# A change to a kernel

A Trainium2 kernel in raw Bass. Each change is traced through the code before it is run; then its result is given, and at the end why.

## The inputs

From the reference program:

~~~python
D_MODEL = 1024
BATCH = 1
SEQ = 256
DEPTH = 2
CHUNK = 64
N_A = DEPTH // 2
N_B = DEPTH - N_A
EPS = 1e-6
POOL_WINDOWS = (2, 4, 8, 16)
N_POOL = len(POOL_WINDOWS)
POOL_GD = D_MODEL // N_POOL
N_HEADS = 8
QK_NOPE = 128
QK_ROPE = 64
V_DIM = 128
Q_RANK = 384
KV_RANK = 256
ROPE_THETA = 10000.0
ATTN_SCALE = 1.0 / math.sqrt(QK_NOPE + QK_ROPE)
Q_BLOCK = 128
N_GROUPS = 4
EXPERTS_PER_GROUP = 8
N_EXPERTS = N_GROUPS * EXPERTS_PER_GROUP
TOP_K = 2
D_EXPERT = 512
ROW_BLOCK = 256
RMS_EPS = 1e-6
D_FF = 2816
DA_HEADS = 4
DA_HEAD_DIM = 64
DA_V_DIM = 2 * DA_HEAD_DIM
DA_WIDTH = DA_HEADS * DA_V_DIM
ML_HEADS = 4
ML_QK_DIM = 64
ML_V_DIM = 128
ML_WIDTH = ML_HEADS * ML_V_DIM
ML_CONV = 4
ML_QK_COLS = 2 * ML_HEADS * ML_QK_DIM
MIX_WIDTH = DA_WIDTH + ML_WIDTH
COLS = (DA_HEADS * 2 * DA_HEAD_DIM, DA_HEADS * 2 * DA_HEAD_DIM, DA_WIDTH,
        ML_QK_COLS, ML_WIDTH, ML_WIDTH, 2 * ML_HEADS)
SPLIT_IDX = tuple(int(s) for s in np.cumsum(COLS)[:-1])
def setup_inputs(seed=0):
    out = dict(first_inputs(seed))
    for name, value in second_inputs(seed + 1).items():
        if name != "x":
            out[name + "_2"] = value
    return out
def setup_inputs(seed=0):
    import zlib
    import numpy as np
    out = dict(_drawn_inputs(seed))
    spreads = {}
    factors = {'kv_norm': 5.195, 'q_norm': 8.0, 'router_group_b': 5.728, 'ml_conv_b_2': 7.256}
    for name, (base, spread) in spreads.items():
        noise = np.random.default_rng([zlib.crc32(name.encode()), seed]).standard_normal(out[name].shape)
        drawn = base * np.exp(spread * noise) if base else spread * noise
        out[name] = __import__('jax').numpy.asarray(drawn.astype(out[name].dtype))
    for name, factor in factors.items():
        out[name] = (out[name] * factor).astype(out[name].dtype)
    return out
~~~

## The kernel

This version passes the check below. Parts that the changes do not touch are left out, as marked.

~~~python
import math
from contextlib import ExitStack
import numpy as np
import concourse.bass as bass
from concourse import mybir
F32 = mybir.dt.float32
F32R = mybir.dt.float32r
U32 = mybir.dt.uint32
ALU = mybir.AluOpType
ACT = mybir.ActivationFunctionType
AX = mybir.AxisListType
EPS = 1e-6
# ... lines 13 to 22 left out
for _n, _w in [("pool_norm", 8), ("kv_in", 8), ("attn", 8), ("ffn0", 8), ("ffn1", 8),
# ... lines 24 to 51 left out
HEADS = [("q", 0), ("q", 1), ("k", 0), ("k", 1), ("q", 2), ("q", 3), ("k", 2), ("k", 3)]
# ... lines 53 to 72 left out
def slabs_of(W):
# ... lines 74 to 81 left out
    for u, (a, n) in enumerate(SHAPES):
# ... lines 83 to 114 left out
def build(nc, W):
    with ExitStack() as ctx:
        top = [(nc.sbuf_base + 63) // 64 * 64]
        place = {}
        def sb(name, shape, dt=F32, at=None):
            size = int(np.prod(shape[1:])) * 4
            off = top[0] if at is None else at
            if at is None:
# ... lines 123 to 127 left out
        RING = sb("RING", [128, HOME, SLOT])
        X = sb("X", [128, 2, 1024])
        XS = sb("XS", [128, 2, 1024])
        HT = sb("HT", [128, 8, 256])
        CS = sb("CS", [128, NCST])
# ... lines 133 to 135 left out
        JK = sb("JK", [128, 1024])
# ... lines 137 to 140 left out
        FLAG = sb("FLAG", [128, 2], U32)
        SPLIT = sb("SPLIT", [128, HOME, 2, 2048], F32R, at=place["RING"])
        HTH = sb("HTH", [128, 2, 8, 128], F32R, at=place["HT"])
        HTL = sb("HTL", [128, 2, 8, 128], F32R, at=place["XS"])
# ... lines 145 to 149 left out
        PS = ctx.enter_context(nc.psum_tensor("PS", [128, 8, 512], F32))
# ... lines 151 to 159 left out
        s_tp, s_hth, s_htl = sem("s_tp"), sem("s_hth"), sem("s_htl")
        s_hi, s_lo, s_unit = sem("s_hi"), sem("s_lo"), sem("s_unit")
        s_pg, s_pht, s_po = sem("s_pg"), sem("s_pht"), sem("s_po")
        (s_hd, s_hc, s_lg, s_lt, s_lb, s_nm, s_sg, s_dd, s_ee, s_pick, s_cnt, s_most, s_S, s_G, s_flag) = (
            sem(n) for n in ("s_hd", "s_hc", "s_lg", "s_lt", "s_lb", "s_nm", "s_sg", "s_dd", "s_ee", "s_pick", "s_cnt",
                             "s_most", "s_S", "s_G", "s_flag"))
# ... lines 166 to 171 left out
        (s_kh, s_kl, s_lsq, s_lrs, s_latv, s_lata, s_latp, s_mo) = (
            sem(n) for n in ("s_kh", "s_kl", "s_lsq", "s_lrs", "s_latv", "s_lata", "s_latp", "s_mo"))
# ... lines 174 to 188 left out
        def ve(name):
            o, w = VEC[name]
            return VE[:, o:o + w]
# ... lines 192 to 216 left out
        def al(n, of=None):
            w[0] += n
            assert w[0] <= 13440, w[0]
            return (WK if of is None else of)[:, w[0] - n:w[0]]
        mo.S = al(2048).rearrange("p (b n) -> p b n", b=2)
# ... lines 222 to 241 left out
        ml = Area()
        w[0] = 0
        ml.HKH = al(2048, WR).rearrange("p (h n) -> p h n", h=8)
        ml.QN = WK[:, 0:2048].rearrange("p (h n) -> p h n", h=8)
        ml.HKL = al(2048, WR).rearrange("p (h n) -> p h n", h=8)
        ml.KN = WK[:, 2048:4096].rearrange("p (h n) -> p h n", h=8)
        ml.V = al(2048).rearrange("p (b n) -> p b n", b=2)
        ml.QR = al(1024).rearrange("p (h n) -> p h n", h=4)
        ml.CKH, ml.CKL = (al(512, WR).rearrange("p (c n) -> p c n", c=2) for _ in range(2))
        ml.CQH, ml.CQL = (al(768, WR).rearrange("p (c n) -> p c n", c=3) for _ in range(2))
        ml.KR = al(256)
        ml.PT = al(768).rearrange("p (k n) -> p k n", k=2)
        ml.TQ = al(512).rearrange("p (k n) -> p k n", k=2)
        ml.R2 = al(256)
        P0 = al(1280)
        ml.P = P0[:, 0:1152].rearrange("p (k n) -> p k n", k=3)
        ml.CKX = P0[:, 0:512].rearrange("p (b n) -> p b n", b=2)
        ml.CQX = P0[:, 512:1280].rearrange("p (b n) -> p b n", b=2)
# ... lines 260 to 301 left out
        def pair(v):
            return v.rearrange("p (b n) -> p b n", b=2)
        def load_slab(sp, name):
            s, _, before = RINGS[name]
            if before is not None:
                sp.wait_ge(*freed(before))
            width = slabs[name].shape[1]
            dst = RING[:, s, 2048:2048 + width] if name[0] == "unit" else slot_view(s)[:, 0:width]
            sp.dma_start(dst, slabs[name]).then_inc(s_slot[s], 16)
        def overflow_loads(sp, l):
# ... lines 312 to 314 left out
            for i in range(64):
# ... lines 316 to 320 left out
                for dst, src in ((wg, W["w_gate"]), (wu, W["w_up"])):
                    sp.dma_start(dst.rearrange("p (c n) -> p c n", c=8),
                                 src[l, e].rearrange("p (c n) -> p c n", c=8)[:, :, 256 * hf:256 * hf + 256]
# ... lines 324 to 328 left out
        def sync_program(sp):
# ... lines 330 to 334 left out
            for stage in STAGES:
                for i, name in enumerate(slabs_in(stage)):
# ... lines 337 to 340 left out
                if stage == "pool":
                    for n, dst in (("pool_b", RB[:, 0, :]), ("pool_scale", RB[:, 1, :]), ("r0", RR[:, 0:36]),
                                   ("r1", RR[:, 36:72]), ("final", RB[:, 2, :])):
                        sp.dma_start(dst, row_of(n)).then_inc(s_first, 16)
                if stage[:3] == "moe":
                    l = int(stage[3])
                    sp.wait_ge(s_flag, l + 1)
                    over = sp.value_load(FLAG[0:1, l:l + 1], min_val=0, max_val=1)
                    with sp.If(over > 0):
# ... lines 350 to 356 left out
        def pool_program(po):
# ... lines 358 to 366 left out
            def norm(n, b):
                inverse_rms(SM[:, 2 + b:3 + b], SM[:, b:b + 1], 1024, (s_sq, 2 * n + b + 1), 1.0, s_rs)
            for n, stage in enumerate(STAGES[0:5]):
                for b in range(2):
                    norm(n, b)
# ... lines 372 to 374 left out
            for b in range(2):
                norm(5, b)
            for j, stage in enumerate(SECOND):
# ... lines 378 to 383 left out
                for b in range(2):
                    inverse_rms(SM[:, 6 + b:7 + b], SM[:, 4 + b:5 + b], 1024, (s_psq, 2 * j + b + 1),
                                post_place(stage)[2], s_prs)
                    if j + 1 < len(SECOND):
                        norm(6 + j, b)
# ... lines 389 to 418 left out
        def pe_turn(pe, stage, src, rows_done, then):
            base, ident = turn_base(stage), CS[0:128, 0:128]
            for b in range(2):
                rows_done(b)
                if b:
                    for j in range(4):
                        pe.transpose(PS[:, j, 128:256], src(1, 2 * j), ident)
                        pe.transpose(PS[:, j, 384:512], src(1, 2 * j + 1), ident).then_inc(s_tp, 1)
# ... lines 427 to 429 left out
                else:
                    for c in range(8):
                        pe.transpose(PS[:, c // 2, (c % 2) * 256:(c % 2) * 256 + 128], src(0, c), ident)
# ... lines 433 to 439 left out
        def pe_moe(pe, l):
            n, stage = 1 + 2 * l, f"moe{l}"
            ident = CS[0:128, 0:128]
            rw = ve(f"rw{l}").rearrange("p (c n) -> p c n", c=8)
# ... lines 444 to 480 left out
            def gate_up(e):
# ... lines 482 to 485 left out
                for z, name in enumerate(("gate", "up")):
# ... lines 487 to 524 left out
                            f = m * z + c
                            for q in range(4):
                                t = pe.matmul(PS[32 * q:32 * q + 32, 0 if pb else 2, 0:256],
                                              mo.HE[:, pb, 32 * f:32 * f + 32], v[:, c, 256 * q:256 * q + 256],
                                              start=f == 0, stop=f == 3)
                    t.then_inc(s_dn, 1)
            def combine(g):
                if g == 0:
                    pe.wait_ge(s_flag, l + 1)
                pe.wait_ge(s_ya, 8 * l + g + 1)
                pe.wait_ge(s_yd, 8 * l + g + 1)
                pe.wait_ge(s_gt, 8 * l + g + 1)
                if g == 7:
                    pe.wait_ge(s_yqa, 4 * l + 4)
                    pe.wait_ge(s_yqd, 4 * l + 4)
                for b in range(2):
                    for h in range(2):
                        if b and g < 7:
                            pe.wait_ge(*added(l, g, 0, h))
                        elif b == 0 and g:
                            pe.wait_ge(*added(l, g - 1, 1, h))
# ... lines 546 to 551 stand in the diff
                    gate_up(e)
                    if e % 4 == 0:
                        gate_rows(e // 4)
                if e:
                    down(e - 1)
# ... lines 557 to 563 stand in the diff
            return 0 if g == 7 and b else 6
        def added(l, g, b, h):
            if g == 7 and h == 1:
                return s_x, 2 * (1 + 2 * l) + b + 1
            return s_cx, 30 * l + (4 * g + 2 * b + h + 1 if g < 7 else 29 + b)
        def pe_overflow(pe, l):
            pe.wait_ge(s_gt, 8 * l + 8)
            pe.wait_ge(s_ya, 8 * l + 8)
            pe.wait_ge(s_x, 2 * (1 + 2 * l) + 2)
            for i in range(64):
                e, hf = divmod(i, 2)
                k = i % 2
                wg, wu, wd = (mo.BUF[k][:, 2048 * z:2048 * z + 2048] for z in range(3))
                pe.wait_ge(o_ld[l][k], 48 * (i // 2 + 1))
                views = [z.rearrange("p (c n) -> p c n", c=8) for z in (wg, wu)]
                dv = wd.rearrange("p (c n) -> p c n", c=2)
                for f in range(2):
                    if i:
                        pe.wait_ge(o_hf[l], 2 * i + f - 1)
                    for z in range(2):
                        for c in range(8):
# ... lines 585 to 589 left out
                    pe.wait_ge(o_x[l], 2 * e)
                for f in range(2):
                    for b in range(2):
                        for h in range(2):
                            t = pe.matmul(PS[:, 4 + 2 * b + h, :], mo.HFO[:, f, b * 128:b * 128 + 128],
                                          dv[:, f, h * 512:h * 512 + 512], start=f == 0 and hf == 0,
                                          stop=f == 1 and hf == 1)
                t.then_inc(o_dn[l], 1)
            pe.wait_ge(o_silu[l], 128)
            pe.wait_ge(o_x[l], 64)
        def pe_mla(pe):
            n, ident = 2, CS[0:128, 0:128]
            for b in range(2):
                xs_done(pe, n)(b)
                for c in range(8):
                    t = pe.transpose(PS[:, c // 2, (c % 2) * 256 + b * 128:(c % 2) * 256 + b * 128 + 128], xs_chunk(b, c),
                                     ident)
                    if b and c % 2:
                        t.then_inc(s_tp, 1)
            hi, lo = unit_pair(0)
            pe.wait_ge(s_lo, 1)
# ... lines 611 to 617 stand in the diff
            t.then_inc(s_unit, 1)
            hi, lo = unit_pair(1)
            pe.wait_ge(s_lo, 2)
            for c in range(8):
                t = three(pe, PS[:, 5, 0:256], (hi[:, c, :], lo[:, c, :]), (ml.HKH[:, c, :], ml.HKL[:, c, :]), c == 0, c == 7)
            t.then_inc(s_unit, 1)
            for j in range(2):
                hi, lo = unit_pair(2 + j)
                pe.wait_ge(s_lo, 3 + j)
                for cc in range(4):
                    c = 4 * j + cc
                    if c == 6:
                        pe.wait_ge(s_lata, 1)
                        pe.matmul(PS[:, 5, 256:512], cs("swap"), ml.TQ[:, 0, :], start=True, stop=True).then_inc(s_latp, 1)
                        pe.wait_ge(s_latv, 2)
                        for k in range(2):
                            for b in range(2):
                                t = pe.transpose(PS[:, 0, k * 256 + b * 128:k * 256 + b * 128 + 128],
# ... lines 636 to 642 stand in the diff
                                  (hi[:, cc, :], lo[:, cc, :]), c == 0, c == 7)
                t.then_inc(s_unit, 1)
            hi, lo = unit_pair(4)
            pe.wait_ge(s_lo, 5)
            pe.wait_ge(s_latv, 5)
            for h in range(8):
                bk = 4 + h // 2
                if h % 2 == 0:
                    pe.wait_ge(s_latv, (2, 3, 7, 7)[h // 2])
                for c in range(2):
                    t = three(pe, PS[:, bk, (h % 2) * 256:(h % 2) * 256 + 256],
                              (hi[:, c, h * 128:h * 128 + 128], lo[:, c, h * 128:h * 128 + 128]),
                              (ml.CKH[:, c, :], ml.CKL[:, c, :]), c == 0, c == 1)
                if h % 2:
                    t.then_inc(s_latp if h < 7 else s_unit, 1)
            for c in range(3):
                for b in range(2):
                    t = pe.transpose(PS[:, 1 + c // 2, (c % 2) * 256 + b * 128:(c % 2) * 256 + b * 128 + 128],
                                     ml.CQX[:, b, c * 128:c * 128 + 128], ident)
            t.then_inc(s_latp, 1)
            hi, lo = unit_pair(5)
# ... lines 664 to 737 left out
            def out(s, blocks=(0, 1), half=None, done=None):
                hi, lo = unit_pair(10 + s)
                pe.wait_ge(s_lo, 11 + s)
                for c in range(2):
# ... lines 742 to 745 left out
                    for b in blocks:
                        for h in range(2):
                            t = three(pe, PS[:, 4 + 2 * b + h, :],
                                      (HTH[:, b, f, :], HTL[:, b, f, :]),
                                      (hi[:, c, h * 512:h * 512 + 512], lo[:, c, h * 512:h * 512 + 512]), f == 0, f == 7)
                t.then_inc(s_unit if done is None else done, 1)
# ... lines 752 to 779 left out
        def pe_block(pe, stage, b):
# ... lines 781 to 783 left out
            for c in range(8):
                t = pe.transpose(PS[:, 4 + c // 2, (c % 2) * 128:(c % 2) * 128 + 128], xs_chunk(b, c), CS[0:128, 0:128])
                if c % 2:
                    t.then_inc(s_tp, 1)
        def pe_rows(pe, stage, b):
            j, u0 = SECOND.index(stage), UNIT[stage]
            for i in range(4):
                hi, lo = unit_pair(u0 + i)
                pe.wait_ge(s_lo, u0 + i + 1)
                for cc in range(4):
# ... lines 794 to 798 left out
                    t = three(pe, PS[:, 2 * b + i // 2, :], (HTH[:, b, c, :], HTL[:, b, c, :]), (hi[:, cc, :], lo[:, cc, :]),
# ... lines 800 to 804 left out
        def both(c):
            return HTH[:, :, c, :], HTL[:, :, c, :]
        def pe_ffn(pe, stage, after):
# ... lines 808 to 817 left out
            for fp in range(2, 11):
                for z in range(2):
# ... lines 820 to 822 left out
                    for fq in range(2):
# ... lines 824 to 828 left out
                        for c in range(8):
                            t = three(pe, pair(PS[:, 4 + f % 4, z * 256:z * 256 + 256]),
# ... lines 831 to 857 left out
        def pe_mix(pe, stage, after):
# ... lines 859 to 862 left out
            def gates():
                pe.wait_ge(s_gwl, l + 1)
                for z in range(2):
                    for c in range(8):
                        o = 8 * c + 4 * z
                        t = three(pe, pair(PS[0:4, 4, z * 256:z * 256 + 256]), (GWH[:, o:o + 4], GWL[:, o:o + 4]), both(c),
                                  c == 0, c == 7)
                t.then_inc(s_gp, 1)
            def column(h):
# ... lines 872 to 877 left out
                for c in range(8):
                    t = three(pe, pair(PS[:, HEAD_BANK[h], 0:256]), (hi[:, c, o:o + 128], lo[:, c, o:o + 128]), both(c),
                              c == 0, c == 7)
                t.then_inc(s_unit if h % 2 else s_mc, 1)
            def head(i):
# ... lines 883 to 887 left out
                for c in range(8):
                    t = three(pe, pair(PS[:, HEAD_BANK[i % 4], 0:256]), (hi[:, c, o:o + 128], lo[:, c, o:o + 128]), both(c),
# ... lines 890 to 962 left out
            def last_rows(u, b):
# ... lines 964 to 967 left out
                for cc in range(4):
                    c = 4 * (u - u0 - 10) + cc
                    t = three(pe, PS[:, 2 + b, :], (HTH[:, b, c, :], HTL[:, b, c, :]), (hi[:, cc, :], lo[:, cc, :]),
# ... lines 971 to 973 left out
            def turn_heads(src, bank):
                for i in range(4):
                    for b in range(2):
                        t = pe.transpose(PS[:, bank + i // 2, (i % 2) * 256 + b * 128:(i % 2) * 256 + b * 128 + 128],
                                         src[:, b, i * 128:i * 128 + 128], ident)
                    if i % 2:
                        t.then_inc(s_yt, 1)
            def out(k, b, done=None, before=None):
                hi, lo = unit_pair(u0 + 12 + k)
                pe.wait_ge(s_lo, u0 + 13 + k)
                for c in range(2):
# ... lines 985 to 988 left out
                    for h in range(2):
                        t = three(pe, PS[:, 2 * b + h, :], (HTH[:, b, f, :], HTL[:, b, f, :]),
# ... lines 991 to 1052 left out
        def tensor_program(pe):
# ... lines 1054 to 1059 left out
            for j, stage in enumerate(SECOND):
                after = (lambda: pe_block(pe, SECOND[j + 1], 0)) if j + 1 < len(SECOND) else None
                if stage[:3] == "ffn":
                    pe_ffn(pe, stage, after)
                else:
                    pe_mix(pe, stage, after)
        def scalar_program(ac):
            junk = [None]
            def square(src, total, done, view=None):
                if junk[0]:
                    ac.wait_ge(*junk[0])
                n = int(np.prod(src.shape[1:]))
                dst = JK[:, 0:n] if view is None else view
                ac.activation(dst, src, ACT.Square, accum_out=total).then_inc(done[0], 1)
                junk[0] = done
            def hi(u):
                ac.wait_ge(*landed(("unit", u)))
                ac.activation(unit_part(u, 0), loaded(u), ACT.Copy).then_inc(s_hi, 1)
            def x_ready(n, b):
                if n == 0:
                    ac.wait_ge(s_x_in[b], 16)
# ... lines 1081 to 1088 stand in the diff
                base, gain = turn_base(stage) + 4 * b, ve(f"ng{stage[3]}{dict(ffn0=0, mix=2, ffn1=4)[stage[0:3] + stage[4:]]}")
                for c in range(8):
                    if c % 2 == 0:
                        ac.wait_ge(s_tp, base + c // 2 + 1)
                    ac.activation(HTH[:, b, c, :], PS[:, 4 + c // 2, (c % 2) * 128:(c % 2) * 128 + 128], ACT.Copy,
                                  scale=gain[:, c:c + 1]).then_inc(s_hth, 1)
            def post(stage, b):
                j = SECOND.index(stage)
                ac.wait_ge(*((s_unit, end_unit(stage)) if b else (s_half, j + 1)))
                square(PS[:, 2 * b:2 * b + 2, :], SM[:, 4 + b:5 + b], (s_psq, 2 * j + b + 1),
                       JK[:, :].rearrange("p (a n) -> p a n", a=2))
            def boundary(before, stage):
                n, u0 = STAGES.index(stage), UNIT[stage]
                if before:
                    hi(u0)
                    hi(u0 + 1)
                    post(before, 0)
                norm(n, 0)
                hi(u0 + 2)
                halves(stage, 0)
                if before:
                    post(before, 1)
                hi(u0 + 3)
                norm(n, 1)
# ... lines 1113 to 1134 left out
            def moe(l):
                n = 1 + 2 * l
                base = turn_base(f"moe{l}")
                gain = ve(f"ffn{l}")
                for b in range(2):
                    norm(n, b)
                if l == 0:
                    ac.wait_ge(s_ve, 16)
                    ac.wait_ge(s_cs, 16)
                for j in (1, 3):
                    ac.wait_ge(s_tp, base + j + 1)
                    for c in (2 * j, 2 * j + 1):
                        ac.activation(HT[:, c, :], PS[:, j, (c % 2) * 256:(c % 2) * 256 + 256], ACT.Copy,
                                      scale=gain[:, c:c + 1]).then_inc(s_hc, 1)
                ac.wait_ge(s_nm, l + 1)
                for b in range(2):
                    ac.activation(SM[:, 16 + 4 * b:20 + 4 * b], mo.L[:, b, 0:4], ACT.Exp, bias=mo.NM[:, b:b + 1],
                                  accum_out=mo.SG[:, b:b + 1]).then_inc(s_sg, 1)
                ac.wait_ge(s_dd, l + 1)
                ac.activation(mo.EE, mo.DD, ACT.Exp).then_inc(s_ee, 1)
# ... lines 1155 to 1160 stand in the diff
                        if e >= 2:
                            ac.wait_ge(s_hg, 32 * l + e - 1)
                        ac.activation(mo.HG[:, pb, :], PS[:, pb, 0:128], ACT.Silu).then_inc(s_silu, 1)
                        if e % 4 == 0:
                            ac.wait_ge(s_grt, 8 * l + g + 1)
                            if g >= 2:
                                ac.wait_ge(s_cb, 32 * l + 4 * (g - 2) + 4)
                            ac.activation(mo.GT[:, g % 2, :], PS[:, 3, 0:256], ACT.Copy).then_inc(s_gt, 1)
                        if e == 8 and l == 1:
                            next_rows("ffn00")
                    if e and e < 32 and (e - 1) % 4 == 3:
                        g = (e - 1) // 4
                        ac.wait_ge(s_dn, 33 * l + e)
                        if g:
                            ac.wait_ge(s_cb, 32 * l + 4 * g)
                        ac.activation(mo.Y[:, 0:512], PS[:, 4, :], ACT.Copy).then_inc(s_ya, 1)
                    if e == 30:
                        ac.wait_ge(s_dn, 33 * l + 30)
                        ac.wait_ge(s_cb, 32 * l + 28)
                        ac.activation(mo.Y[0:64, 0:512], PS[0:64, 4, :], ACT.Copy).then_inc(s_ya, 1)
                    if e > 30:
                        ac.wait_ge(s_dn, 33 * l + (31 if e == 31 else 33))
                        for q in (0, 1):
# ... lines 1184 to 1191 stand in the diff
                    for i in range(64):
                        for f in range(2):
                            ac.wait_ge(o_up[l], 2 * i + f + 1)
                            if i:
                                ac.wait_ge(o_hf[l], 2 * i + f - 1)
                            ac.activation(mo.GS[:, f, :], PS[:, f, 0:256], ACT.Silu).then_inc(o_silu[l], 1)
                    ac.wait_ge(o_dn[l], 64)
# ... lines 1199 to 1217 stand in the diff
                for b in range(2):
                    square(PS[:, 4, b * 256:b * 256 + 256], SM[:, 8 + b:9 + b], (s_lsq, b + 1))
                ac.wait_ge(s_unit, 2)
                ac.activation(ml.TQ[:, 0, :], PS[:, 5, 0:256], ACT.Copy).then_inc(s_lata, 1)
                hi(5)
                ac.wait_ge(s_latp, 2)
                for c in range(2):
                    ac.activation(ml.CKH[:, c, :], PS[:, 0, 256 * c:256 * c + 256], ACT.Copy,
                                  scale=ve("kv_norm")[:, c:c + 1]).then_inc(s_lata, 1)
                hi(6)
                ac.wait_ge(s_unit, 4)
                for b in range(2):
                    square(PS[:, 6 + b, 0:384], SM[:, 10 + b:11 + b], (s_lsq, b + 3))
                ac.wait_ge(s_latp, 6)
                for c in range(3):
                    ac.activation(ml.CQH[:, c, :], PS[:, 1 + c // 2, (c % 2) * 256:(c % 2) * 256 + 256], ACT.Copy,
                                  scale=ve("q_norm")[:, c:c + 1]).then_inc(s_lata, 1)
                hi(7)
                for b in range(2):
                    for hf in range(2):
                        i = 2 * b + hf
                        ac.wait_ge(*((s_latp, 7 + i) if i < 3 else (s_unit, 6)))
                        ac.activation(ml.V[:, b, hf * 512:hf * 512 + 512], PS[:, 4 + i, :], ACT.Copy).then_inc(s_lata, 1)
                def q_nope(q):
                    for z in range(2):
                        h = 4 * q + 2 * z
                        ac.wait_ge(*((s_unit, 7 + 2 * q) if z else (s_latp, 10 + 2 * q)))
                        ac.activation(ml.QN[:, h:h + 2, :], PS[:, 4 + z, :].rearrange("p (h n) -> p h n", h=2),
                                      ACT.Copy).then_inc(s_lata, 1)
                def q_rope(r):
# ... lines 1248 to 1253 left out
                    ac.activation(ml.TQ[:, k, :], PS[:, 6 + k, 0:256], ACT.Copy).then_inc(s_tq, 1)
                def scores(h):
# ... lines 1256 to 1258 left out
                    for i, (a, z) in enumerate(((0, 128), (128, 384))):
                        ac.activation(p[:, a:z], p[:, a:z], ACT.Exp, bias=m[:, i:i + 1],
                                      accum_out=s[:, i:i + 1]).then_inc(s_ex, 1)
                def turn(h):
# ... lines 1263 to 1265 left out
                    ac.activation(ml.PT[:, h % 2, :], PS[:, 2, 0:384], ACT.Copy).then_inc(s_ptc, 1)
                def values(h):
                    ac.wait_ge(s_pv, h + 1)
                    ac.activation(HTH[:, :, h, :], pair(PS[:, 3, 0:256]), ACT.Copy).then_inc(s_oh, 1)
# ... lines 1270 to 1291 left out
            def ffn(stage):
# ... lines 1293 to 1301 left out
                for b in range(2):
                    ac.wait_ge(s_vt, 2 * i + b + 1)
                    ac.activation(HFH[:, 0:4, b * 128:b * 128 + 128], PS[:, 2 * b, :].rearrange("p (f n) -> p f n", f=4),
                                  ACT.Copy).then_inc(s_hfh, 1)
                def gated(f):
# ... lines 1307 to 1312 left out
                    ac.activation(HFH[:, f, :], ff.VV[:, f % 2, :], ACT.Copy).then_inc(s_hfh, 1)
# ... lines 1314 to 1324 left out
            def mix(stage):
                l, j = int(stage[3]), SECOND.index(stage)
                u0 = UNIT[stage]
                def head(i):
# ... lines 1329 to 1331 left out
                    ac.activation(mx.TQ[:, i % 2, :], PS[:, HEAD_BANK[i % 4], 0:256], ACT.Copy).then_inc(s_tq, 1)
                def column(h):
                    ac.wait_ge(*((s_unit, u0 + 5 + h // 2) if h % 2 else (s_mc, 2 * l + h // 2 + 1)))
                    ac.activation(mx.QK[:, h, 3:259], PS[:, HEAD_BANK[h], 0:256], ACT.Copy).then_inc(s_qkc, 1)
                def scores(h):
                    ac.wait_ge(s_mx, 16 + 16 * l + 4 * h + 4)
                    for d in range(2):
                        p, q = mx.P[:, h % 2, d, :], 4 * (h % 2) + 2 * d
                        m, s = SM[:, 32 + q:34 + q], SM[:, 40 + q:42 + q]
                        for i, (a, z) in enumerate(((0, 128), (128, 384))):
                            ac.activation(p[:, a:z], p[:, a:z], ACT.Exp, bias=m[:, i:i + 1],
                                          accum_out=s[:, i:i + 1]).then_inc(s_ex, 1)
                def probs(h):
# ... lines 1345 to 1347 left out
                    for i, (a, z) in enumerate(((0, 128), (128, 384))):
                        ac.activation(mx.P[:, h % 2, 1, a:z], mx.P[:, h % 2, 1, a:z], ACT.Copy,
                                      scale=s[:, 2 + i:3 + i]).then_inc(s_mp1, 1)
                def weights(h):
# ... lines 1352 to 1354 left out
                    ac.activation(mx.AT[:, h % 2, :], PS[:, 7, 0:384], ACT.Copy).then_inc(s_ptc, 1)
                def outs(h):
                    ac.wait_ge(s_pv, 8 + 4 * l + h + 1)
                    ac.activation(mx.YD[:, :, h * 128:h * 128 + 128], pair(PS[:, 4, 0:256]), ACT.Copy).then_inc(s_yd0, 1)
# ... lines 1359 to 1362 left out
                def turned(c, bank):
                    if c % 2 == 0:
                        ac.wait_ge(s_yt, 4 * l + {4: 1, 6: 2, 0: 3, 2: 4}[c])
                    ac.activation(HTH[:, :, c, :], pair(PS[:, bank, (c % 2) * 256:(c % 2) * 256 + 256]), ACT.Copy,
                                  scale=ve(f"yg{l}")[:, c:c + 1]).then_inc(s_oh, 1)
# ... lines 1368 to 1375 left out
                ac.activation(GWH[:, :], ve(f"gw{l}"), ACT.Copy).then_inc(s_gwh, 1)
                for b in range(2):
                    ac.wait_ge(*((s_unit, u0 + 2) if b else (s_r0, 2 * j + 1)))
                    ac.activation(mx.DV[:, b, :], PS[:, 2 * b, :], ACT.Copy).then_inc(s_dv, 1)
                    hi(u0 + 5 + 2 * b)
                    ac.wait_ge(*((s_unit, u0 + 4) if b else (s_r0, 2 * j + 2)))
                    ac.activation(mx.MV[:, b, :, 0:128], PS[:, 2 * b + 1, :].rearrange("p (h n) -> p h n", h=4),
                                  ACT.Copy).then_inc(s_mvc, 1)
# ... lines 1384 to 1388 left out
                ac.activation(mx.T5[0:4, :], mx.FC[0:4, :], ACT.Exp, scale=-1.0).then_inc(s_gx, 1)
# ... lines 1390 to 1394 left out
                ac.activation(mx.NEM[0:4, :], mx.NEM[0:4, :], ACT.Exp, scale=-1.0).then_inc(s_gx, 1)
# ... lines 1396 to 1448 left out
            for b in range(2):
                norm(0, b)
# ... lines 1451 to 1455 left out
            for b in range(2):
                norm(4, b)
            boundary(None, "ffn00")
            for j, stage in enumerate(SECOND):
# ... lines 1460 to 1468 left out
        def vector_program(dv):
# ... lines 1470 to 1472 left out
            def lo(u):
                dv.wait_ge(s_hi, u + 1)
                dv.tensor_tensor(unit_part(u, 1), loaded(u), unit_part(u, 0).bitcast(F32), ALU.subtract).then_inc(s_lo, 1)
# ... lines 1476 to 1478 left out
            def halves(stage, b):
                gain = ve(f"ng{stage[3]}{dict(ffn0=0, mix=2, ffn1=4)[stage[0:3] + stage[4:]]}")
                at = 16 * SECOND.index(stage) + 8 * b
                dv.wait_ge(s_tp, turn_base(stage) + 4 * b + 4)
                for c in range(8):
                    dv.wait_ge(s_hth, at + (c | 1) + 1)
                    dv.scalar_tensor_tensor(HTL[:, b, c, :], PS[:, 4 + c // 2, (c % 2) * 128:(c % 2) * 128 + 128],
                                            gain[:, c:c + 1], HTH[:, b, c, :].bitcast(F32), ALU.mult,
                                            ALU.subtract).then_inc(s_htl, 1)
# ... lines 1488 to 1511 left out
            def pool():
                gain = ve("pool_norm")
# ... lines 1514 to 1518 left out
                for g in range(4):
                    dv.wait_ge(s_pg, 2 * g + 2)
                    dv.tensor_tensor(HT[:, 2 * g:2 * g + 2, :], PS[:, g, :].rearrange("p (c n) -> p c n", c=2),
                                     gain[:, 2 * g:2 * g + 2].unsqueeze(2).to_broadcast([128, 2, 256]),
# ... lines 1523 to 1538 left out
            def route(l):
# ... lines 1540 to 1580 left out
                dv.tensor_tensor(mo.DD, mo.V8[:, :, 1], mo.V8[:, :, 0], ALU.subtract).then_inc(s_dd, 1)
# ... lines 1582 to 1615 left out
                dv.tensor_copy(FLAG[:, l:l + 1], SM[:, 192:193]).then_inc(s_flag, 1)
# ... lines 1617 to 1633 left out
            def moe(l):
                n, base = 1 + 2 * l, turn_base(f"moe{l}")
                gain = ve(f"ffn{l}")
                for b in range(2):
                    norm_tail(n, b)
                for j in (0, 2):
                    dv.wait_ge(s_tp, base + j + 1)
                    dv.tensor_tensor(HT[:, 2 * j:2 * j + 2, :], PS[:, j, :].rearrange("p (c n) -> p c n", c=2),
                                     gain[:, 2 * j:2 * j + 2].unsqueeze(2).to_broadcast([128, 2, 256]),
                                     ALU.mult).then_inc(s_hd, 1)
                route(l)
                def gathered(g):
                    for r in range(2):
                        dv.wait_ge(s_ga, 16 * l + 2 * g + r + 1)
                        if g >= 2:
                            dv.wait_ge(s_up, 32 * l + 4 * (g - 2) + 4)
                        dv.tensor_tensor(mo.XE[:, g % 2, 4 * r:4 * r + 4, :],
                                         PS[:, 2 + r, :].rearrange("p (c n) -> p c n", c=4),
                                         gain[:, 4 * r:4 * r + 4].unsqueeze(2).to_broadcast([128, 4, 128]),
                                         ALU.mult).then_inc(s_xe, 1)
                def add(g):
                    for b in range(2):
                        for h in range(2):
                            x = X[:, b, h * 512:h * 512 + 512]
# ... lines 1658 to 1663 stand in the diff
                            gathered(e // 4)
                        if e == 1:
                            gates(l, 1)
                        dv.wait_ge(s_silu, 32 * l + e + 1)
                        dv.tensor_tensor(mo.HG[:, 2 + pb, :], mo.HG[:, pb, :], PS[:, pb, 128:256],
                                         ALU.mult).then_inc(s_hg, 1)
                    if e:
                        d = e - 1
                        dv.wait_ge(s_ht, 32 * l + d + 1)
                        if d >= 2:
                            dv.wait_ge(s_dn, 33 * l + d - 1)
                        dv.tensor_copy(mo.HE[:, d % 2, :], PS[:, 3, 0:128]).then_inc(s_he, 1)
                        g = d // 4
                        if d % 4 == 3 and g < 7:
                            dv.wait_ge(s_dn, 33 * l + d + 1)
                            if g:
                                dv.wait_ge(s_cb, 32 * l + 4 * g)
                            dv.tensor_copy(mo.Y[:, 512:1024], PS[:, 5, :]).then_inc(s_yd, 1)
                        if d == 29:
                            dv.wait_ge(s_dn, 33 * l + 30)
                            dv.wait_ge(s_cb, 32 * l + 28)
                            dv.tensor_copy(mo.Y[0:64, 512:1024], PS[0:64, 5, :]).then_inc(s_yd, 1)
                        if d == 31:
                            for k in range(2):
                                dv.wait_ge(s_dn, 33 * l + (33 if k else 31))
                                for q in (2, 3):
                                    dv.tensor_copy(mo.Y[64 + 32 * k:96 + 32 * k, 256 * q:256 * q + 256],
                                                   PS[32 * q:32 * q + 32, 0 if k else 2, 0:256]).then_inc(s_yqd, 1)
# ... lines 1692 to 1699 stand in the diff
                dv.wait_ge(s_ya, 8 * l + 8)
                dv.wait_ge(s_x, 2 * (1 + 2 * l) + 2)
                for i in range(64):
                    e, hf = divmod(i, 2)
                    for f in range(2):
                        dv.wait_ge(o_silu[l], 2 * i + f + 1)
                        if i:
                            dv.wait_ge(o_dn[l], i)
                        dv.tensor_tensor(mo.HFO[:, f, :], mo.GS[:, f, :], PS[:, f, 256:512],
                                         ALU.mult).then_inc(o_hf[l], 1)
                    if hf:
                        for b in range(2):
                            x = X[:, b, :].rearrange("p (a n) -> p a n", a=2)
                            dv.wait_ge(o_dn[l], i + 1)
                            if e:
                                dv.wait_ge(o_x[l], 2 * e)
                            dv.scalar_tensor_tensor(x, PS[:, 4 + 2 * b:6 + 2 * b, :], mo.GO[:, b, e:e + 1], x, ALU.mult,
                                                    ALU.add).then_inc(o_x[l], 1)
# ... lines 1718 to 1741 stand in the diff
                for b in range(2):
                    dv.tensor_scalar(ml.CKX[:, b, :], PS[:, 4, b * 256:b * 256 + 256], SM[:, 12 + b:13 + b], None,
                                     ALU.mult).then_inc(s_latv, 1)
                lo(5)
                dv.wait_ge(s_lata, 1)
                dv.tensor_tensor(ml.KR, ml.TQ[:, 0, :], cos, ALU.mult).then_inc(own.up(), 1)
                dv.wait_ge(s_latp, 1)
                dv.tensor_tensor(ml.R2, PS[:, 5, 256:512], sin, ALU.mult).then_inc(own.up(), 1)
                settle()
                dv.tensor_tensor(ml.KR, ml.KR, ml.R2, ALU.add).then_inc(s_latv, 1)
                for c in range(2):
                    dv.wait_ge(s_lata, 3)
                    dv.scalar_tensor_tensor(ml.CKL[:, c, :], PS[:, 0, 256 * c:256 * c + 256], ve("kv_norm")[:, c:c + 1],
                                            ml.CKH[:, c, :].bitcast(F32), ALU.mult, ALU.subtract).then_inc(s_latv, 1)
                lo(6)
                dv.wait_ge(s_lrs, 2)
                for b in range(2):
                    dv.tensor_scalar(ml.CQX[:, b, :], PS[:, 6 + b, 0:384], SM[:, 14 + b:15 + b], None,
                                     ALU.mult).then_inc(s_latv, 1)
                for p in range(4):
# ... lines 1762 to 1764 left out
                for c in range(3):
                    dv.wait_ge(s_lata, 6)
                    dv.scalar_tensor_tensor(ml.CQL[:, c, :], PS[:, 1 + c // 2, (c % 2) * 256:(c % 2) * 256 + 256],
                                            ve("q_norm")[:, c:c + 1], ml.CQH[:, c, :].bitcast(F32), ALU.mult,
                                            ALU.subtract).then_inc(s_latv, 1)
# ... lines 1770 to 1781 left out
                def scores(h):
# ... lines 1783 to 1788 left out
                    for i, (a, z) in enumerate(((0, 128), (128, 384))):
                        dv.tensor_reduce(m[:, i:i + 1], p[:, a:z], AX.X, ALU.max, negate=True).then_inc(s_mx, 1)
                def weigh(h):
# ... lines 1792 to 1795 left out
                    for i, (a, z) in enumerate(((0, 128), (128, 384))):
                        dv.tensor_scalar(p[:, a:z], p[:, a:z], s[:, i:i + 1], None, ALU.mult).then_inc(s_pw, 1)
                def values(h):
                    dv.wait_ge(s_oh, h + 1)
                    dv.tensor_tensor(HTL[:, :, h, :], pair(PS[:, 3, 0:256]), HTH[:, :, h, :].bitcast(F32),
                                     ALU.subtract).then_inc(s_ol, 1)
# ... lines 1802 to 1833 left out
            def ffn(stage):
# ... lines 1835 to 1844 left out
                for b in range(2):
                    dv.wait_ge(s_hfh, 20 * i + b + 1)
                    dv.tensor_tensor(HFL[:, 0:4, b * 128:b * 128 + 128], PS[:, 2 * b, :].rearrange("p (f n) -> p f n", f=4),
                                     HFH[:, 0:4, b * 128:b * 128 + 128].bitcast(F32), ALU.subtract).then_inc(s_hfl, 1)
                def gated(f):
# ... lines 1850 to 1853 left out
                    dv.tensor_tensor(HFL[:, f, :], ff.VV[:, f % 2, :], HFH[:, f, :].bitcast(F32),
                                     ALU.subtract).then_inc(s_hfl, 1)
# ... lines 1856 to 1864 left out
            def mix(stage):
                l, u0, gb = int(stage[3]), UNIT[stage], ve(f"gb{stage[3]}")
# ... lines 1867 to 1870 left out
                dv.tensor_tensor(GWL[:, :], ve(f"gw{l}"), GWH[:, :].bitcast(F32), ALU.subtract).then_inc(s_gwl, 1)
                def rotate(q):
                    dst = (mx.DQ if HEADS[q][0] == "q" else mx.DK)[:, HEADS[q][1], :]
                    dv.wait_ge(s_tq, 4 + 8 * l + q + 1)
                    dv.tensor_tensor(dst, mx.TQ[:, q % 2, :], cos, ALU.mult).then_inc(own.up(), 1)
# ... lines 1876 to 1879 left out
                    dv.tensor_tensor(dst, dst, mx.R2, ALU.add).then_inc(s_qr, 1)
                def scores(h):
                    for d in range(2):
# ... lines 1883 to 1889 left out
                        for i, (a, z) in enumerate(((0, 128), (128, 384))):
                            dv.tensor_reduce(SM[:, 32 + q + i:33 + q + i], p[:, a:z], AX.X, ALU.max,
                                             negate=True).then_inc(s_mx, 1)
                def probs(h):
# ... lines 1894 to 1899 left out
                    for i, (a, z) in enumerate(((0, 128), (128, 384))):
                        dv.wait_ge(s_mp1, 8 * l + 2 * h + i + 1)
                        dv.scalar_tensor_tensor(mx.P[:, h % 2, 0, a:z], mx.P[:, h % 2, 0, a:z], s[:, i:i + 1],
                                                mx.P[:, h % 2, 1, a:z], ALU.mult, ALU.subtract).then_inc(s_mw, 1)
                def conv(h):
                    cw, cb = ve(f"cw{l}"), ve(f"cb{l}")
# ... lines 1906 to 1913 left out
                def turned(c, bank):
                    at = (c | 1) - 4 if c >= 4 else (c | 1) + 4
                    dv.wait_ge(s_oh, 8 + 8 * l + at + 1)
                    dv.scalar_tensor_tensor(HTL[:, :, c, :], pair(PS[:, bank, (c % 2) * 256:(c % 2) * 256 + 256]),
                                            ve(f"yg{l}")[:, c:c + 1], HTH[:, :, c, :].bitcast(F32), ALU.mult,
                                            ALU.subtract).then_inc(s_ol, 1)
# ... lines 1920 to 1972 left out
                dv.scalar_tensor_tensor(mx.GF[r4, :], mx.GF[r4, :], 0.0, mx.T5[r4, :], ALU.min,
                                        ALU.subtract).then_inc(own.up(), 1)
                dv.tensor_tensor(mx.LT[:, 4:5], mx.LT[:, 2:3], mx.LT[:, 3:4], ALU.subtract).then_inc(own.up(), 1)
# ... lines 1976 to 1980 left out
                dv.tensor_tensor(mx.U[r4, :], mx.GI[r4, :], mx.FC[r4, :], ALU.subtract).then_inc(own.up(), 1)
# ... lines 1982 to 2046 left out
            for j, stage in enumerate(SECOND):
# ... lines 2048 to 2072 left out
def constants():
# ... lines 2074 to 2098 left out
    for g, win in enumerate((2, 4, 8, 16)):
# ... lines 2100 to 2105 left out
def layouts(a):
# ... lines 2107 to 2110 left out
    for name, v in (("pool_norm", a["pool_norm"][0]), ("kv_in", a["kv_in_norm"]), ("attn", a["attn_norm"][0]),
# ... lines 2112 to 2146 left out
def in_units(a, slab):
# ... lines 2148 to 2171 left out
    for u, w in enumerate(parts):
# ... lines 2173 to 2195 left out
~~~

## The check

Each version is built for the chip and then run in the instruction-level simulator with its race detector on. The run must end, and the outputs must be finite and agree with the reference within bounds. A version can fail by a data race, a semaphore race, a deadlock, NaN or inf, wrong values, a read of memory that it has not written, or a refusal by the build. The simulator fills memory that was never written with NaN and refuses most reads of bytes that still belong to an earlier tile.

## Change 1, to the kernel above

~~~diff
--- before.py
+++ after.py
@@ -546,6 +546,8 @@
                         pe.matmul(PS[:, sum_bank(g, b) + h, :], mo.GT[:, g % 2, b * 128:b * 128 + 128],
                                   mo.Y[:, h * 512:h * 512 + 512], start=True, stop=True).then_inc(s_cb, 1)
             for e in range(33):
+                if e == 8:
+                    over = pe.value_load(FLAG[0:1, l:l + 1], min_val=0, max_val=1)
                 if e < 32:
                     if e % 4 == 0:
                         gather(e // 4)
@@ -557,7 +559,6 @@
                     if (e - 1) % 4 == 0 and e > 1:
                         combine((e - 1) // 4 - 1)
             combine(7)
-            over = pe.value_load(FLAG[0:1, l:l + 1], min_val=0, max_val=1)
             with pe.If(over > 0):
                 pe_overflow(pe, l)
         def sum_bank(g, b):
@@ -611,7 +612,7 @@
             for b in range(2):
                 for c in range(8):
                     if b == 0:
-                        pe.wait_ge(s_kl, 4 * (c // 2) + c % 2 + 1)
+                        pe.wait_ge(s_kl, c + 1)
                     t = three(pe, PS[:, 4, b * 256:b * 256 + 256],
                               (ml.HKH[:, c, b * 128:b * 128 + 128], ml.HKL[:, c, b * 128:b * 128 + 128]),
                               (hi[:, c, :], lo[:, c, :]), c == 0, c == 7)
@@ -636,7 +637,7 @@
                                                  ml.CKX[:, b, k * 128:k * 128 + 128], ident)
                         t.then_inc(s_latp, 1)
                     if j == 0 or cc < 4:
-                        pe.wait_ge(s_kl, 4 * (c // 2) + c % 2 + 3)
+                        pe.wait_ge(s_kl, 8 + c + 1)
                     for b in range(2):
                         t = three(pe, PS[:, 6 + b, 0:384],
                                   (HTH[:, b, c, :], HTL[:, b, c, :]),
@@ -1081,8 +1082,12 @@
                 else:
                     ac.wait_ge(s_x, 2 * (n - 1) + b + 1)
             def norm(n, b):
+                squares(n, b)
+                scaled(n, b)
+            def squares(n, b):
                 x_ready(n, b)
                 square(X[:, b, :], SM[:, b:b + 1], (s_sq, 2 * n + b + 1))
+            def scaled(n, b):
                 ac.wait_ge(s_rs, 2 * n + b + 1)
                 ac.activation(XS[:, b, 0:512], X[:, b, 0:512], ACT.Copy, scale=SM[:, 2 + b:3 + b]).then_inc(s_xsa, 1)
             def halves(stage, b):
@@ -1155,6 +1160,9 @@
                 ac.wait_ge(s_mh, 1)
                 ac.activation(SM[0:1, 200 + l:201 + l], MH[0:1, 0:1], ACT.Silu)
                 for e in range(33):
+                    if e == 8:
+                        ac.wait_ge(s_flag, l + 1)
+                        over = ac.value_load(FLAG[0:1, l:l + 1], min_val=0, max_val=1)
                     if e < 32:
                         g, pb = e // 4, e % 2
                         ac.wait_ge(s_up, 32 * l + e + 1)
@@ -1184,8 +1192,6 @@
                             ac.activation(mo.Y[32 * e - 928:32 * e - 896, 256 * q:256 * q + 256],
                                           PS[32 * q:32 * q + 32, 2 if e == 31 else 0, 0:256],
                                           ACT.Copy).then_inc(s_yqa, 1)
-                ac.wait_ge(s_flag, l + 1)
-                over = ac.value_load(FLAG[0:1, l:l + 1], min_val=0, max_val=1)
                 with ac.If(over > 0):
                     ac.wait_ge(s_cb, 32 * l + 32)
                     ac.wait_ge(s_x, 2 * n + 2)
@@ -1199,19 +1205,22 @@
                     ac.wait_ge(o_x[l], 64)
             def mla():
                 n, base = 2, turn_base("mla")
-                for u in range(3):
-                    hi(u)
-                for b in range(2):
-                    norm(n, b)
-                for j in range(4):
-                    ac.wait_ge(s_tp, base + j + 1)
-                    chunk = [(c, PS[:, j, (c % 2) * 256:(c % 2) * 256 + 256]) for c in (2 * j, 2 * j + 1)]
-                    for gain, dst in ((ve("kv_in"), ml.HKH), (ve("attn"), HTH)):
-                        for c, o in chunk:
-                            if dst is HTH:
-                                ac.activation(HTH[:, :, c, :], pair(o), ACT.Copy, scale=gain[:, c:c + 1]).then_inc(s_kh, 1)
-                            else:
-                                ac.activation(dst[:, c, :], o, ACT.Copy, scale=gain[:, c:c + 1]).then_inc(s_kh, 1)
+                for b in range(2):
+                    squares(n, b)
+                for b in range(2):
+                    scaled(n, b)
+                hi(0)
+                for c in range(8):
+                    if c % 2 == 0:
+                        ac.wait_ge(s_tp, base + c // 2 + 1)
+                    ac.activation(ml.HKH[:, c, :], PS[:, c // 2, (c % 2) * 256:(c % 2) * 256 + 256], ACT.Copy,
+                                  scale=ve("kv_in")[:, c:c + 1]).then_inc(s_kh, 1)
+                hi(1)
+                hi(2)
+                for c in range(8):
+                    ac.wait_ge(s_kl, (c | 1) + 1)
+                    ac.activation(HTH[:, :, c, :], pair(PS[:, c // 2, (c % 2) * 256:(c % 2) * 256 + 256]), ACT.Copy,
+                                  scale=ve("attn")[:, c:c + 1]).then_inc(s_kh, 1)
                 hi(3)
                 hi(4)
                 ac.wait_ge(s_unit, 1)
@@ -1658,6 +1667,9 @@
                             dv.wait_ge(s_cb, 32 * l + 4 * g + 2 * b + h + 1)
                             dv.tensor_tensor(x, x, PS[:, sum_bank(g, b) + h, :], ALU.add).then_inc(added(l, g, b, h)[0], 1)
                 for e in range(33):
+                    if e == 8:
+                        dv.wait_ge(s_flag, l + 1)
+                        over = dv.value_load(FLAG[0:1, l:l + 1], min_val=0, max_val=1)
                     if e < 32:
                         pb = e % 2
                         if e % 4 == 0:
@@ -1692,8 +1704,6 @@
                         if d % 4 == 0 and e > 1:
                             add(g - 1)
                 add(7)
-                dv.wait_ge(s_flag, l + 1)
-                over = dv.value_load(FLAG[0:1, l:l + 1], min_val=0, max_val=1)
                 with dv.If(over > 0):
                     overflow(l)
             def overflow(l):
@@ -1718,24 +1728,22 @@
                 dv.wait_ge(o_x[l], 64)
             def mla():
                 base, cos, sin = turn_base("mla"), cs("cos"), cs("sin")
-                for u in range(3):
-                    lo(u)
                 for b in range(2):
                     norm_tail(2, b)
-                for j in range(4):
-                    for z, (gain, high, low) in enumerate(((ve("kv_in"), ml.HKH, ml.HKL), (ve("attn"), HTH, HTL))):
-                        for c in (2 * j, 2 * j + 1):
-                            dv.wait_ge(s_kh, 4 * j + 4)
-                            if z:
-                                dv.wait_ge(s_tp, base + 4)
-                            src = PS[:, j, (c % 2) * 256:(c % 2) * 256 + 256]
-                            if z:
-                                dv.scalar_tensor_tensor(HTL[:, :, c, :], pair(src), gain[:, c:c + 1],
-                                                        HTH[:, :, c, :].bitcast(F32), ALU.mult, ALU.subtract
-                                                        ).then_inc(s_kl, 1)
-                            else:
-                                dv.scalar_tensor_tensor(low[:, c, :], src, gain[:, c:c + 1], high[:, c, :].bitcast(F32),
-                                                        ALU.mult, ALU.subtract).then_inc(s_kl, 1)
+                lo(0)
+                for c in range(8):
+                    dv.wait_ge(s_kh, (c | 1) + 1)
+                    dv.scalar_tensor_tensor(ml.HKL[:, c, :], PS[:, c // 2, (c % 2) * 256:(c % 2) * 256 + 256],
+                                            ve("kv_in")[:, c:c + 1], ml.HKH[:, c, :].bitcast(F32), ALU.mult,
+                                            ALU.subtract).then_inc(s_kl, 1)
+                lo(1)
+                lo(2)
+                dv.wait_ge(s_tp, base + 4)
+                for c in range(8):
+                    dv.wait_ge(s_kh, 8 + (c | 1) + 1)
+                    dv.scalar_tensor_tensor(HTL[:, :, c, :], pair(PS[:, c // 2, (c % 2) * 256:(c % 2) * 256 + 256]),
+                                            ve("attn")[:, c:c + 1], HTH[:, :, c, :].bitcast(F32), ALU.mult,
+                                            ALU.subtract).then_inc(s_kl, 1)
                 lo(3)
                 lo(4)
                 dv.wait_ge(s_lrs, 1)
~~~

### Trace

1. The hunks in order.
- PE `pe_moe`: `value_load(FLAG[0:1, l:l+1])` moves from after `combine(7)` to `e == 8`.
- PE `pe_mla`: waits on `s_kl` become `c + 1` (kv part, bank 4) and `8 + c + 1` (q part, banks 6 and 7).
- ACT: `norm` splits into `squares` (JK, SM, `s_sq`) and `scaled` (XS, `s_rs`, `s_xsa`).
- ACT `moe`: the `s_flag` wait and `value_load` move to `e == 8`.
- ACT `mla`: both squares, both scales, `hi(0)`, eight HKH copies, `hi(1)`, `hi(2)`, eight HTH copies that wait on `s_kl`; banks 0 to 3, `s_kh`.
- DVE `moe`: the flag wait and load move to `e == 8`.
- DVE `mla`: `norm_tail` twice, `lo(0)`, eight HKL, `lo(1)`, `lo(2)`, eight HTL; `s_kl`.

2. PE flag load. Does PE read FLAG before it is written? The removed line had no wait of its own, and neither has the new one. `combine(0)` holds `pe.wait_ge(s_flag, l + 1)`. The call is under `(e - 1) % 4 == 0 and e > 1` with argument `(e - 1) // 4 - 1`, so it is made at e=5. PE therefore passes `s_flag >= l+1` at e=5, three trips before the load. The writer is `dv.tensor_copy(FLAG[:, l:l + 1], ...).then_inc(s_flag, 1)`. For l=1 the column is 1 and the value is 2, so the first layer's increment cannot meet the wait.

3. ACT and DVE flag waits at e=8. Can DVE reach e=8 without having issued its FLAG write, and so wait on itself? The code that surrounds the write is left out in part, but the passing code bounds it. PE stops in `combine(0)` at e=5 until `s_flag` rises, before `gate_up(6)`. DVE at e=6 needs `s_silu` 32l+7, which needs `s_up` 32l+7 from that `gate_up(6)`. Since the passing version ends, the write must be issued on DVE before that point, hence before e=8. ACT's wait at e=8 depends only on this write. No cycle forms. DVE's own wait covers its same-engine read of FLAG.

4. Value kept until the `If`. Is `over` stale by then? FLAG column l is written once per layer, and nothing printed rewrites it. `over` comes from `value_load`, not a hand-written register, and each engine still branches on its own value after its loop. The sync program's load is unchanged. All four see the same flag.

5. `squares` then `scaled`. For n=2, `squares(2,0)` waits `s_x >= 3`, `squares(2,1)` waits `s_x >= 4`. `square` also waits on `junk[0]`: the second waits `s_sq >= 5`, which the first raises, so the two JK writes are ordered. The pool program computes `inverse_rms` with `(s_sq, 2n+b+1)` = 5, then 6, and raises `s_rs` to 5, then 6; `scaled` waits 5, then 6. Could squaring b=1 before `scaled(2,0)` overwrite something live? It writes SM column 1, while b=0 uses columns 0 and 2. The former SM column 1 was consumed before `s_rs` 4, which ACT waited for in `moe(0)`'s norm. Closed. The other callers of `norm` keep the old order.

6. XS overwrite. XS is written after both `x_ready` waits, which is no weaker than before. DVE's `norm_tail` now precedes `lo(0)`. Its body is left out, but it follows `add(7)` in DVE order, and `add(7)` waited for `s_cb` 32, by which time PE had passed every gather. PE's first transposes into banks 0 and 1 need `xs_done`, whose body is left out and unchanged; `sum_bank(7,1)` is 0, and those reads in `add(7)` stay ahead of `norm_tail` in DVE's strict FIFO.

7. Counts of `s_kh`. First loop: 1 to 8 for HKH c=0..7. Second loop: 9 to 16 for HTH. DVE's HKL at c=0 waits 2, c=3 waits 4, c=7 waits 8. HTL at c=0 waits 10, c=3 waits 12, c=7 waits 16. Each implies HKH[c] or HTH[c] complete, because ACT raises in order. ACT is the only incrementer in the printed lines.

8. Counts of `s_kl`. HKL raises 1 to 8, HTL 9 to 16. PE's kv part waits 1 to 8 at b=0 and reads HKH[c], HKL[c]. At b=1 all eight are complete. Unit 1 reads the same tiles later. PE's q part waits 9 to 16 for c=0..7 (c=3: 12, exactly HTL[3]). The changed constants match the changed order.

9. PSUM banks 0 to 3. The Trainium skill, on PSUM, says ACT and DVE reading one bank and quadrant together is a collision, so each pair must be disjoint.
- ACT HKH reads of bank j: both come before `s_kh >= 2j+2`; DVE HKL reads bank j only after that.
- ACT HTH c waits `s_kl >= (c | 1) + 1`: c=0 waits 2, c=5 waits 6, c=7 waits 8. So both DVE HKL reads of the bank are finished.
- DVE HTL of bank j waits 8+2j+2, after both ACT HTH reads.
PE's write side: ACT waits `s_tp` base+j+1 at even c, raised by the transpose for b=1 and odd c, the last one into bank j. Transposes complete in order. PE then writes bank 0 again for CKX at c==6, having passed `s_kl >= 14` at c=5; HTL 0 and 1 are long finished, ACT's reads of bank 0 too. The kv matmuls use bank 4, which neither loop reads.

10. HTL lies on XS. Does an HTL write hit XS before PE has transposed it? `dv.wait_ge(s_tp, base + 4)` stands before the HTL loop and covers all sixteen transposes. HTL[:, :, c] spans both halves, and the count covers both b. HTH lies on HT, last used in the MoE. The `s_tp` wait came from PE after that stage, so its PE readers are past. HKH and HKL reuse WK after the same chain.

11. Cycle check over `hi`, `lo` and ring loads. ACT: `hi(0)`, HKH, `hi(1)`, `hi(2)`, HTH. DVE: `lo(0)` needs `s_hi` 1; HKL needs `s_kh` up to 8; `lo(1)`, `lo(2)` need `s_hi` 2 and 3; HTL needs HTH. ACT's HTH needs `s_kl` up to 8, which DVE raises before `lo(1)`. PE's unit 0 needs `s_lo` 1 and `s_kl` 8 only. Suppose the load of unit 1 or 2 waits for unit 0 to be freed: unit 0 finishes without anything after `hi(1)`. Unit 1's matmuls then need `s_lo` 2 and the same HKH and HKL. PE at c==6 needs `s_lata` 1 and `s_latv` 2, which follow HTL, `hi(4)` and `lo(4)`; none of these needs PE beyond unit 1. `s_hi` and `s_lo` still rise in unit order. The cycle does not exist.

12. Arithmetic and operands. HKH and HKL use `kv_in`, HTH and HTL use `attn`, with the same sources and shapes as before. HTH has [128, 2, 128] against `pair(...)` of 256 columns. Each `scalar_tensor_tensor` has one PSUM tensor input. The values are unchanged.

13. Weighing. No fault is found. The riskiest new access is ACT's HTH read of bank c//2 beside DVE's HKL read of it, closed by `ac.wait_ge(s_kl, (c | 1) + 1)`. The next is PE's early FLAG load, closed by the `s_flag` wait in `combine(0)` at e=5. What remains is left-out text, such as a use of `s_kh` or `s_kl` elsewhere. The forecast is a pass.

Verdict before the run: it passes the check (chance of passing: 91 in 100).

### Result

The version passed the check.

## Why change 1 passed

A near version failed with a data race:

~~~text
PsumBankConflict: PSUM bank conflict (core 0): DVE READ(PS) and the earlier Activation READ(PS) both use PSUM bank 0, partitions 0-31, and nothing orders them: the earlier instruction is Activation instruction #85 and engine DVE is only synchronized with Activation instructions through #75.
Prior Instruction I-25123 : ACT Activation out=[dt.float32r@HTH_64_set+128:[[2048, 128], [1024, 2], [1, 128]]] in=[dt.float32@PS_set+256:[[4096, 128], [1, 256]], 0, dt.float32@VE_54_set+17:[[857, 128], [1, 1]], 0] func=ActivationFunctionType.Copy  update:S[s_kh]++1
[cut]
~~~

From that version to this one:

~~~diff
--- before.py
+++ after.py
@@ -1219,4 +1219,5 @@
                 hi(2)
                 for c in range(8):
+                    ac.wait_ge(s_kl, (c | 1) + 1)
                     ac.activation(HTH[:, :, c, :], pair(PS[:, c // 2, (c % 2) * 256:(c % 2) * 256 + 256]), ACT.Copy,
                                   scale=ve("attn")[:, c:c + 1]).then_inc(s_kh, 1)
~~~

The easiest break is in banks 0 to 3. ACT now copies each bank in two separate passes, HKH then HTH, and DVE reads the same banks for HKL between them. DVE's HKL read of bank 0 waits only for `s_kh` 2, so the count orders it after HKH[0] and HKH[1], not against HTH. `ac.wait_ge(s_kl, (c | 1) + 1)` closes that side: HTH c=0 and c=1 wait for `s_kl` 2, meaning both HKL reads of bank 0 are complete. HTL waits `8 + (c | 1) + 1`, so it follows both HTH reads.

The near version lacks only that wait. Its ACT instruction #85 writes `HTH_64_set+128` from `PS_set+256`, which is HTH c=1 in bank 0. Counting back through HTH[0], `hi(2)`, `hi(1)` and HKH[7] puts HKH[1] at #75, the last ACT instruction DVE is synchronized with. The DVE reader is cut from the message; it is likely HKL c=0 or c=1, whose wait is `s_kh` 2.

The deciding rule stands in the message and on the Trainium skill's PSUM page: two engines on one bank and quadrant must be ordered, two reads included. What the near version would do on a chip is not run; the page says such colliding reads mostly get wrong data.

The trace in hindsight. The forecast was right. Step 9 decided it: it paired ACT's HTH read with DVE's HKL read in each bank and closed it with the `s_kl` wait, the very line the near version lacks. Step 3 rests on the passing version ending, because the code around the FLAG write is partly left out. Step 6 rests on the unseen bodies of `norm_tail` and `xs_done`. Step 11 rests on unseen ring assignments for "none of these needs PE beyond unit 1". The pass settles these doubts for the simulator only.

To carry over. When one engine's copies out of a PSUM bank are split into two passes, check that the second pass waits for the other engine's reads of that bank between them, even though all the accesses are reads.
